# A change to a kernel

A Trainium2 kernel in raw Bass. Each change is traced through the code before it is run; then its result is given, and at the end why.

## The inputs

From the reference program:

~~~python
D_MODEL = 1024
BATCH = 1
SEQ = 512
DEPTH = 2
DEC_BATCH = 8
DEC_SEQ = 1
PAST_LEN = 1024
PAGE_SIZE = 128
HEAD_DIM = 64
N_FOX_HEADS = 8
N_RET_HEADS = 8
FOX_WIDTH = N_FOX_HEADS * HEAD_DIM
RET_WIDTH = N_RET_HEADS * HEAD_DIM
EVEN_IN = 3 * FOX_WIDTH + N_FOX_HEADS + 4 * RET_WIDTH
CONV_WIDTH = 3
D_FF = 2816
Q_BLOCK = 128
RET_CHUNK = 128
RET_ANGLE_BASE = 10000.0
N_EVEN = (DEPTH + 1) // 2
N_ODD = DEPTH // 2
N_MOD = 9
DEEPNORM_ALPHA = (2.0 * DEPTH) ** 0.25
DEEPNORM_BETA = (8.0 * DEPTH) ** -0.25
LN_EPS = 1e-5
GN_EPS = 1e-6
kernel_name = "fox_retnet_shortconv_macaron_deepnorm_adaln_step"
_drawn_inputs = setup_inputs
def setup_inputs(seed: int = 0) -> dict:
    key = jax.random.key(seed)
    k = jax.random.split(key, 24)
    def nrm(kk, shape, scale):
        return jax.random.normal(kk, shape, jnp.float32) * scale
    n_pages = PAST_LEN // PAGE_SIZE
    used = DEC_BATCH * n_pages
    n_phys = used + max(1, used // 4)
    page_table = jax.random.permutation(k[0], n_phys)[:used].reshape(DEC_BATCH, n_pages).astype(jnp.int32)
    d = D_MODEL
    return {
        "x_prompt": nrm(k[1], (BATCH, SEQ, d), 1.0),
        "x_sample": nrm(k[2], (DEC_BATCH, DEC_SEQ, d), 1.0),
        "cache_k": nrm(k[3], (N_EVEN, n_phys, PAGE_SIZE, N_FOX_HEADS, HEAD_DIM), 1.0),
        "cache_v": nrm(k[4], (N_EVEN, n_phys, PAGE_SIZE, N_FOX_HEADS, HEAD_DIM), 1.0),
        "cache_logf": jax.nn.log_sigmoid(3.0 + nrm(k[5], (N_EVEN, n_phys, PAGE_SIZE, N_FOX_HEADS), 1.0)),
        "state_ret": nrm(k[6], (N_EVEN, DEC_BATCH, N_RET_HEADS, HEAD_DIM, HEAD_DIM), 0.5),
        "state_conv": nrm(k[7], (N_ODD, DEC_BATCH, CONV_WIDTH - 1, d), 1.0),
        "page_table": page_table,
        "c_prompt": nrm(k[8], (BATCH, d), 1.0),
        "c_sample": nrm(k[9], (DEC_BATCH, d), 1.0),
        "w_ada": nrm(k[10], (DEPTH, d, N_MOD * d), 0.5 * d ** -0.5),
        "b_ada": nrm(k[11], (DEPTH, N_MOD * d), 0.01),
        "w_ffn_in": nrm(k[12], (DEPTH, 2, d, 2 * D_FF), d ** -0.5),
        "w_ffn_out": nrm(k[13], (DEPTH, 2, D_FF, d), DEEPNORM_BETA * D_FF ** -0.5),
        "ln_g": 1.0 + nrm(k[14], (DEPTH, 3, d), 0.01),
        "ln_b": nrm(k[15], (DEPTH, 3, d), 0.01),
        "w_in_even": nrm(k[16], (N_EVEN, d, EVEN_IN), d ** -0.5),
        "b_forget": 3.0 + nrm(k[17], (N_EVEN, N_FOX_HEADS), 0.5),
        "w_out_even": nrm(k[18], (N_EVEN, d, d), DEEPNORM_BETA * d ** -0.5),
        "w_in_odd": nrm(k[19], (N_ODD, d, 3 * d), d ** -0.5),
        "conv_w": nrm(k[20], (N_ODD, CONV_WIDTH, d), CONV_WIDTH ** -0.5),
        "w_out_odd": nrm(k[21], (N_ODD, d, d), DEEPNORM_BETA * d ** -0.5),
    }
def setup_inputs(seed=0):
    import zlib
    import numpy as np
    out = dict(_drawn_inputs(seed))
    spreads = {}
    factors = {'cache_k': 3.452, 'cache_logf': 23.76}
    for name, (base, spread) in spreads.items():
        noise = np.random.default_rng([zlib.crc32(name.encode()), seed]).standard_normal(out[name].shape)
        drawn = base * np.exp(spread * noise) if base else spread * noise
        out[name] = __import__('jax').numpy.asarray(drawn.astype(out[name].dtype))
    for name, factor in factors.items():
        out[name] = (out[name] * factor).astype(out[name].dtype)
    return out
~~~

## The kernel

This version passes the check below. Parts that the changes do not touch are left out, as marked.

~~~python
import concourse.bass as bass
from concourse import mybir
from contextlib import ExitStack
import numpy as np
D = 1024
KT = D // 128
SEQ = 512
NS = 8
HP, HS = SEQ // 2, NS // 2
HT = HP + HS
NTOK = SEQ + NS
DFF = 2816
FT = DFF // 128
FH = FT // 2
NSUB = 6
MT = 3 * KT
# ... lines 17 to 27 left out
LAG = 4
CENTRE = 1
MODULATE_AT = 6
NADA = 8
ADA_W = 256
# ... lines 33 to 38 stand in the diff
EVEN, ODD = 1, 4
CH_IN = {0: 2 * FT, 1: 28, 2: 2 * FT, 3: 2 * FT, 4: 24, 5: 2 * FT}
CH_OUT = {0: 2 * KT, 1: KT, 2: 2 * KT, 3: 2 * KT, 4: KT, 5: 2 * KT}
# ... lines 42 to 48 stand in the diff
    return ([(m, g) for m in ADAS[n] for g in range(GATE_GROUP)]
            + [(m, g) for m in ADAS[n] for g in range(GATE_GROUP, GROUPS)])
def turned_before(m, part):
    n = max(i for i in range(m) if m in ADAS[i])
    return groups_before(n) + ada_order(n).index((m, (GATE_GROUP if part == 0 else GROUPS) - 1)) + 1
def pieces_at(n):
    places = {0: (), 1: ((5, END), (5,)) * KT, 2: ((4, 8, END), (4, 8)) * KT}[len(ADAS[n])]
    slots = [(s, t) for s, ts in enumerate(places) for t in ts]
    at = {}
# ... lines 58 to 62 left out
def host_tables():
    p = np.arange(128)
    f = np.float32
    ident = np.eye(128, dtype=f)
# ... lines 67 to 90 left out
    four_parts = np.zeros((128, 9), f)
    for r in range(9):
        four_parts[r::32, r] = 1
    res = np.concatenate([ident, ones, ones / D, p[:, None].astype(f), gdec, tail.reshape(128, 32),
# ... lines 95 to 113 left out
def build_step(nc, a, out, last=NSUB):
# ... lines 115 to 122 left out
    with ctx:
        top = [(nc.sbuf_base + 31) // 32 * 32]
        def region(size):
            at = top[0]
# ... lines 127 to 129 left out
        def put(name, shape, dt, at):
            return nc.alloc_sbuf_tensor_at(name, shape, dt, offset=at)
# ... lines 132 to 139 left out
        R_H = region(2 * 4 * KT * NTOK)
        h_hi = put("h_hi", [128, KT, 2, HT], F32R, R_H)
        h_lo = put("h_lo", [128, KT, 2, HT], F32R, R_H + 4 * KT * NTOK)
        R_HID = region(2 * 4 * FT * NTOK)
# ... lines 144 to 148 left out
        R_ADA = region(4 * 4096)
        ada_w = put("ada_w", [128, NADA, KT // 2, ADA_W], F32, R_H)
        ada_sums = put("ada_sums", [128, 2, ADA_W], F32, R_ADA + 3 * 4096)
        R_TMP = region(5 * 4 * NTOK)
# ... lines 153 to 164 stand in the diff
        silu_a = put("silu_a", [128, 2, 2, HT], F32, R_TMP)
        gated = put("gated", [128, 2, 2, HT], F32, R_TMP + 8 * NTOK)
        tile_sum = put("tile_sum", [128, 2, HT], F32, R_TMP)
        mean = put("mean", [128, 2, HT], F32, R_TMP)
        shift = put("shift", [128, 2, HT], F32, R_TMP + 4 * NTOK)
# ... lines 170 to 172 left out
        res = new("res", [128, 1710])
        ident, ones, mean_w = res[:, 0:128], res[:, 128:256], res[:, 256:384]
# ... lines 175 to 180 left out
        four_parts = res[:, 1701:1710]
        unit = res[:, 1637:1701].rearrange("p (b c) -> p b c", b=8)
        own_head = res[:, 421:485].rearrange("p (h c) -> p h c", h=8)[:, :, 0:1]
        params = new("params", [128, 4 * 128])
        c_t = new("c_t", [128, KT, 9])
        c_act = new("c_act", [128, KT, 32])
        mod = new("mod", [128, 3, MT, 9])
        root_try = new("root_try", [128, 1])
        mod_b = new("mod_b", [128, KT, 9])
        samp8 = new("samp8", [128, 8])
        samp_t = new("samp_t", [128, KT, 8])
        eps_ln = new("eps_ln", [128, 1])
        LN_G, LN_B, CONV_W, C_AT = 144, 192, 256, 280
# ... lines 194 to 259 left out
        ps = ctx.enter_context(nc.psum_tensor("ps", [128, 8, 512], F32))
        def pair(q):
            return ps[:, 2 * q:2 * q + 2, 0:HT]
        consts_in = sem("consts_in")
        rows_in = sem("rows_in")
        x_rows_in = sem("x_rows_in")
        eps_ready = sem("eps_ready")
        params_t = sem("params_t")
        params_ready = sem("params_ready")
        c_ready = sem("c_ready")
        cond_ready = sem("cond_ready")
        x_t = sem("x_t")
        x_copied = sem("x_copied")
# ... lines 273 to 279 left out
        ada_used = sem("ada_used")
        mod_steps = sem("mod_steps")
# ... lines 282 to 297 left out
        first_full = [sem(f"first_full{k}") for k in range(6)]
# ... lines 299 to 307 left out
        rows_made = sem("rows_made")
        rows_copied = sem("rows_copied")
        c_blank = sem("c_blank")
        ada_turned = sem("ada_turned")
# ... lines 312 to 336 left out
        def is_first(i):
            return isinstance(i, int) and i == 0
        def turned_at(n, g):
            second = n in (2, 5)
            if g < GATE_GROUP:
                return (7, ADA_W + 72 + g * 18) if second else (6, g * 18)
            return (6, 144 + (g - GATE_GROUP) * 18) if second else (7, ADA_W + (g - GATE_GROUP) * 18)
# ... lines 344 to 355 left out
        ffn_in = {n: w_view(a["w_ffn_in"][n // 3, (n % 3) // 2]) for n in FFN}
# ... lines 357 to 362 left out
        def first_view(n, k):
            if n in FFN:
                return ffn_in[n][:, :, k * DFF:k * DFF + 128]
# ... lines 366 to 373 stand in the diff
                centre_tile(eng, t, part)
        def centre_tile(eng, t, part):
            eng.tensor_tensor(x[:, t], x[:, t], mean[:, :, :], ALU.subtract).then_inc(centred[part], 1)
# ... lines 377 to 386 stand in the diff
                                   ).then_inc(samp_mod, 1)
                pool.wait_ge(samp_mod, KT * n + t + 1)
                pool.tensor_tensor(h32[:, t, :, HP:HT], two(samp_t[:, t]), two(mod[:, m, t, 1:9]), ALU.add
# ... lines 390 to 393 left out
        def _(sp):
            def chunk(c, k, src, kt):
                if not (isinstance(c, int) and c < 2):
                    sp.wait_ge(chunk_cut, c - 1)
                sp.dma_start(raw[:, k, 0:kt, :], src).then_inc(raw_full[k], 16)
# ... lines 399 to 401 left out
            def first_chunk(n):
                if n < last:
                    chunk(chunks_before(n), 0, first_view(n, 0), KT)
            def piece(n, q):
# ... lines 406 to 412 stand in the diff
            def even_loads(chunk):
                c0 = chunks_before(EVEN)
# ... lines 415 to 428 left out
                sp.dma_start(page_row[:, :], a["page_table"].rearrange("b g -> (b g)").unsqueeze(0)).then_inc(ev("ids_in"), 16)
# ... lines 430 to 480 left out
                sp.wait_ge(ev("ret_state_ready"), 2)
# ... lines 482 to 488 stand in the diff
                     (1, 64, a["ln_b"].rearrange("l s (r c) -> (l s r) c", c=128)),
                     (2, 0, a["conv_w"].rearrange("o j (r c) -> (o j r) c", c=128)),
                     (2, 24, a["c_prompt"].rearrange("b (r c) -> (b r) c", c=128)),
                     (2, 32, a["c_sample"].rearrange("b (r c) -> (b r) c", c=128)),
# ... lines 493 to 520 stand in the diff
                        if s == 2 * KT - 4:
                            early_chunk(n)
                        chunk(chunks_before(n, True) + s, k, ffn_out[n][:, k * FH:(k + 1) * FH, m * 128:(m + 1) * 128], FH)
                        if s >= 2:
                            ahead = min(total, NADA // 2 * (s - 1) if s < 4 else NADA + (0, 3, 5)[len(ADAS[n])] * (s - 3) // 2)
# ... lines 526 to 534 left out
                else:
                    def body(i):
                        for j in range(2):
                            for k in range(3):
                                q = 3 * j + k
                                chunk(chunks_before(n) + i * 6 + q, q % 2,
                                      odd_in[:, :, bass.ds(i * 256 + (j * 128 + k * D), 128)], KT)
                    for q in range(2, 6):
                        at = q // 3 * 128 + q % 3 * D
# ... lines 544 to 548 left out
                def body(i):
                    for k in range(2):
                        chunk(chunks_before(n, True) + i * 2 + k, k, mixer_out[n][:, :, bass.ds((i * 2 + k) * 128, 128)], KT)
# ... lines 552 to 571 left out
                sp.wait_ge(ev("tails_stored"), 32)
# ... lines 573 to 578 stand in the diff
                pool.memset(later[:, :, NPG - 1:NPG], 0.0).then_inc(ev("later_ready"), 1)
                for g in range(NPG - 2, -1, -1):
                    pool.wait_ge(ev("later_ready"), NPG - 1 - g)
                    pool.tensor_tensor(later[:, :, g:g + 1], later[:, :, g + 1:g + 2], past[:, :, g + 1:g + 2], ALU.add
# ... lines 583 to 587 left out
            pool.memset(c_act[:, :, :], 0.0).then_inc(c_blank, 1)
            pool.memset(eps_ln[:, :], LN_EPS / ALPHA ** 2).then_inc(eps_ready, 1)
            pool.memset(eps_gn[:, :], GN_EPS).then_inc(eps_ready, 1)
# ... lines 591 to 602 left out
                    def body(i):
                        for k in range(2):
                            cut(chunks_before(n, second) + i * 2 + k, k, kt)
# ... lines 606 to 633 left out
        def _(pe):
            def product(c, k, q, kt, hi, lo, kt0=0, start=True, stop=True, between=None):
                pe.wait_ge(chunk_cut, c + 1)
                for t in range(kt):
                    if between:
                        between(t)
                    for step, (w, v) in enumerate(((w_hi, hi), (w_hi, lo), (w_lo, hi))):
                        for half in range(2):
                            mm = pe.matmul(ps[:, 2 * q + half, 0:HT], w[:, k, t, :], v[:, kt0 + t, half, :],
                                           start=start and t == 0 and step == 0,
# ... lines 644 to 650 stand in the diff
                bank, at = turned_at(m, g)
                for u in range(2):
                    mm = pe.matmul(ps[:, bank, at + u * 9:at + u * 9 + 9], ada_sums[:, i % 2, u * 128:(u + 1) * 128], four_parts,
                                   start=True, stop=True)
                mm.then_inc(ada_turned, 1)
            def piece(n, q, bank):
                if q % 2 == 0:
                    pe.wait_ge(ada_full[q // 2 % (NADA // 2)], (2 * groups_before(n) + q) // NADA * 32 + 32)
                for t in range(KT // 2):
                    at = q % 2 * (KT // 2) + t
                    mm = pe.matmul(ps[32 * t:32 * t + 32, bank, 0:ADA_W], c_act[:, at, :], ada_w[:, q % NADA, t, :],
                                   start=at < KT // 2, stop=at >= KT // 2)
                mm.then_inc(ada_used, 1)
# ... lines 664 to 674 left out
            def first_products(n, q0, q1):
# ... lines 676 to 683 stand in the diff
                            pe.wait_ge(h_lo_done, KT * n + t + 1)
                        hi, lo = (second_hi, second_lo) if k else (w_hi[:, 0], w_lo[:, 0])
                        for step, (w, v) in enumerate(((hi, h_hi), (hi, h_lo), (lo, h_hi))):
                            for half in range(2):
                                mm = pe.matmul(ps[:, 2 * q + half, 0:HT], w[:, t, :], v[:, t, half, :],
# ... lines 689 to 719 stand in the diff
                    pe.wait_ge(x_copied, t - 1)
                for j in range(4):
                    mm = pe.transpose(ps[:, 2 + t % 2, j * 128:(j + 1) * 128], x_rows[:, j, t * 128:(t + 1) * 128], ident)
                mm.then_inc(x_t, 1)
# ... lines 724 to 733 stand in the diff
                    mm = pe.matmul(ps[:, 4 + half, 0:HT], mean_w, tile_sum[:, half, :], start=True, stop=True)
                mm.then_inc(half_summed, 1)
            def norm_sums(n):
                after = range(GROUPS * len(ADAS[n]) - AFTER, GROUPS * len(ADAS[n])) if ADAS[n] else ()
# ... lines 738 to 758 left out
            def even_pe():
                c0 = chunks_before(EVEN)
                def body(i):
# ... lines 762 to 767 stand in the diff
                pe.wait_ge(ev("pool_in"), 32)
# ... lines 769 to 976 left out
                def body(i):
                    for j in range(2):
                        for k in range(3):
                            if is_first(i) and j == 0 and k < 2:
                                continue
                            m, q = i * 2 + j, 3 * j + k
                            if k == 0 and not is_first(i):
                                pe.wait_ge(ev("conv_steps"), m * 12 - 13)
                            if k == 1 and not (is_first(i) and j == 0):
                                pe.wait_ge(ev("cg_copied"), m)
                            if k == 2 and not (is_first(i) and j == 0):
                                pe.wait_ge(ev("conv_steps"), m * 12 - 9)
                            product(c0 + i * 6 + q, q % 2, ((1, 3)[j], 0, 2)[k], KT, h_hi, h_lo)
# ... lines 990 to 992 left out
            def tails():
                pe.wait_ge(ev("conv_steps"), 12 * KT + 1)
                pe.transpose(ps[:, 7, 0:128], tail_s[:, :, :, :].rearrange("p b j t -> p (b j t)"), ident)
                pe.transpose(ps[0:2 * KT, 7, 128:256], tail_p[:, :, :].rearrange("p j t -> p (j t)"), ident).then_inc(ev("tails_t"), 1)
# ... lines 997 to 1003 left out
            for n in range(last):
                if n in FFN:
                    f0 = FT * ffns_before(n)
                    def body(i):
                        for j in range(2):
                            for k in range(2):
                                if is_first(i) and j == 0:
# ... lines 1011 to 1022 stand in the diff
                    now = pieces_at(n)
                    def between(s, t):
                        if s == 0 and (0, t) in now and 0 in now[0, t]:
                            pe.wait_ge(gate_done, f0 + FT)
                        pieces(n, now.get((s, t), ()))
                    def body(i):
                        for j in range(2):
                            for k in range(2):
                                s = i * 4 + 2 * j + k
                                if k == 0 and not (n == 0 and is_first(i)):
                                    pe.wait_ge(drained, 2 * (KT * n + i * 2 + j - 1))
                                if s == 1:
                                    pe.wait_ge(hid_lo_done, f0 + FT)
                                product(chunks_before(n, True) + s, k, j, FH, hid_hi, hid_lo,
                                        kt0=k * FH, start=k == 0, stop=k == 1, between=lambda t: between(s, t))
                                if (i, j, k) == (EARLY // 2, 0, 0):
                                    shift_sums(n)
                                between(s, END)
                                last_turn(n, s)
                    second_product(n, body)
                else:
                    if n == EVEN:
                        even_pe()
                        hi, lo = h_hi, h_lo
                    else:
                        odd_pe()
                        hi, lo = mix_hi, mix_lo
                    def body(i):
                        for k in range(2):
                            pe.wait_ge(drained, 2 * (KT * n + i * 2 + k - 1))
                            product(chunks_before(n, True) + i * 2 + k, k, k, KT, hi, lo,
                                    between=mixed_ready if n == ODD and (i, k) == (0, 0) else None)
                            if (i, k) == (EARLY // 2, 0):
                                shift_sums(n)
                            if n == ODD and (i, k) == (0, 0):
                                tails()
# ... lines 1059 to 1075 left out
        def _(act):
# ... lines 1077 to 1080 left out
            def norm_act(n):
                act.wait_ge(mean_done, n + 1)
                act.activation(mean[:, :, :], pair(2), ACT.Identity).then_inc(mean_ready, 1)
# ... lines 1084 to 1088 left out
                act.wait_ge(eps_ready, 2)
                act.activation(dev, dev, ACT.Sqrt, bias=eps_ln[:, :]).then_inc(dev_done, 1)
                for i in after_groups(n)[1:]:
                    group_sums(n, i)
# ... lines 1093 to 1099 stand in the diff
                               bias=params[:, LN_B + n * KT + t:LN_B + n * KT + t + 1]).then_inc(ln_done, 1)
            def affine(n):
# ... lines 1102 to 1104 left out
                for t in range(KT):
                    if n + 1 == last:
                        act.wait_ge(normed, KT * n + t + 1)
# ... lines 1108 to 1119 stand in the diff
                    act.wait_ge(h32_samp, KT * n + t + 1)
                    act.activation(h_hi[:, t], h32[:, t], ACT.Identity).then_inc(h_hi_done, 1)
            def cut(n, c, k, kt, chunks=1):
# ... lines 1123 to 1125 left out
                act.activation(w_hi[:, k, 0:kt, :], raw[:, k, 0:kt, :], ACT.Identity).then_inc(hi_cut, chunks)
            def early_cut(n):
                if n + 1 < last:
                    act.wait_ge(early_full, 16 * (n + 1))
                    act.activation(early_hi[:, :, :], early_raw[:, :, :], ACT.Identity).then_inc(early_hi_cut, 1)
            def even_act():
                c0 = chunks_before(EVEN)
                def body(i, more=True):
                    for k in range(2):
                        m = i * 2 + k
                        if more:
                            cut(EVEN, c0 + m + 2, k, KT)
                        else:
                            act.wait_ge(chunk_used, c0 + m + 1)
                        tile = proj[:, bass.ds(m, 1)].rearrange("p a c -> p (a c)")
                        act.activation(tile[:, 0:SEQ].rearrange("p (h c) -> p h c", h=2), ps[:, 2 * k:2 * k + 2, 0:HP],
                                       ACT.Identity).then_inc(ev("copied"), 1)
                        act.activation(tile[:, SEQ:NTOK].rearrange("p (h c) -> p h c", h=2), ps[:, 2 * k:2 * k + 2, HP:HT],
                                       ACT.Identity).then_inc(ev("copied"), 1)
# ... lines 1145 to 1240 left out
                act.activation(hn_dev[:, :].rearrange("p (h c) -> p h c", h=2), ps[0:NH, 0:2, 0:HT], ACT.Sqrt,
                               bias=eps_gn[0:NH, :]).then_inc(ev("hn_dev_done"), 1)
# ... lines 1243 to 1280 left out
            def second_product(n):
# ... lines 1282 to 1285 left out
                def body(i):
                    for u in range(2 * per_tile):
# ... lines 1288 to 1305 left out
                        if i >= EARLY // 2 and tile_ends:
                            t = i * 2 + u // per_tile
                            if t == EARLY:
                                act.wait_ge(half_summed, n + 1)
                                act.activation(shift[:, :, :], pair(2), ACT.Identity, scale=KT / EARLY).then_inc(shift_ready, 1)
                            if t == KT - 1:
                                act.activation(root_try[:, :], eps_ln[:, :], ACT.Sqrt)
                            squares(n, SQUARES_WITH[t])
                act.wait_ge(chunk_used, c0)
                if n == EVEN:
# ... lines 1316 to 1329 stand in the diff
                               ACT.Identity).then_inc(x_copied, 1)
# ... lines 1331 to 1345 stand in the diff
                if n in FFN:
                    f0 = FT * ffns_before(n)
                    def body(i, final):
                        for j in range(2):
                            c = chunks_before(n) + i * 4 + 2 * j
                            kt = next_tiles(n, False) if final and j else KT
                            cut(n, c + 2, 0, kt)
                            if not (n == 0 and is_first(i)):
                                act.wait_ge(gate_done, f0 + i * 2 + j - 1)
                            act.activation(silu_a[:, j], pair(2 * j), ACT.Silu).then_inc(silu_done, 1)
# ... lines 1356 to 1361 stand in the diff
                    with act.Fori(1, FT // 2 - 1) as i:
                        body(i, False)
                    body(FT // 2 - 1, True)
# ... lines 1365 to 1371 left out
            for j in range(4):
                for g in range(2):
                    act.wait_ge(y_t, 2 * j + g + 1)
                    act.activation(y_rows[:, j, g * 512:(g + 1) * 512], ps[:, 2 + g, :], ACT.Identity).then_inc(y_copied, 1)
            act.wait_ge(y_t, 9)
            act.activation(ys_rows[:, :].rearrange("p (g c) -> p g c", g=2), ps[0:NS, 4:6, :], ACT.Identity).then_inc(y_copied, 1)
        @block.vector
# ... lines 1379 to 1409 stand in the diff
                dve.tensor_scalar(v, v, (0.5 if n in FFN else 1.0) / ALPHA, None, ALU.mult).then_inc(mod_steps, 1)
            def modulate(n):
                for t in range(KT):
                    if n:
# ... lines 1414 to 1419 stand in the diff
                            + (t if t < CENTRE else t - CENTRE) + 1)
                dve.tensor_tensor(x[:, t], x[:, t], pair(2), ALU.mult).then_inc(normed, 1)
            def low(n, t):
                dve.wait_ge(h_hi_done, KT * n + t + 1)
                dve.tensor_tensor(h_lo[:, t], h32[:, t], h_hi[:, t].bitcast(F32), ALU.subtract).then_inc(h_lo_done, 1)
            def residual(n, i, j, q):
# ... lines 1426 to 1430 left out
                dve.scalar_tensor_tensor(xt[:, :, 0:HP], ps[:, 2 * q:2 * q + 2, 0:HP], g[:, 0:1], xt[:, :, 0:HP],
                                         ALU.mult, ALU.add).then_inc(drained, 1)
# ... lines 1433 to 1435 left out
                dve.tensor_tensor(xt[:, :, HP:HT], xt[:, :, HP:HT], samp8[:, :].rearrange("p (h c) -> p h c", h=2),
                                  ALU.add).then_inc(samp_added, 1)
                s0 = (KT - 1) * n + t
# ... lines 1439 to 1461 left out
                def body(i):
                    for j in range(2):
                        product_done(i, j)
                        residual(n, i, j, j)
# ... lines 1466 to 1502 left out
            def chain(instruction):
# ... lines 1504 to 1509 stand in the diff
                chain(dve.tensor_copy(page_f[:, :], page_ids[:, :]))
# ... lines 1511 to 1514 left out
                dve.tensor_tensor(lf_a[:, 0:4, :], ps[:, 7, 0:4 * NH].rearrange("p (j h) -> p j h", j=4),
                                  b_fg[:, :].unsqueeze(1).to_broadcast([128, 4, NH]), ALU.add).then_inc(ev("fg_z"), 1)
                dve.tensor_tensor(lf_a[0:NS, 4, :], ps[0:NS, 7, 4 * NH:5 * NH], b_fg[0:NS, :], ALU.add).then_inc(ev("fg_z"), 1)
# ... lines 1518 to 1526 left out
                dve.tensor_tensor(sm["col"][0:NS, :].rearrange("p (b h) -> p b h", b=NS),
                                  logf[0:NS, 4:5, :].to_broadcast([NS, NS, NH]), delta, ALU.mult).then_inc(ev("lfnd_ready"), 1)
# ... lines 1529 to 1684 left out
            def odd_dve():
# ... lines 1686 to 1690 left out
                def body(i):
                    for j in range(2):
                        m = i * 2 + j
                        s0 = m * 12 + 1
# ... lines 1695 to 1710 left out
                        dve.scalar_tensor_tensor(z_s[:, :], old[1], w[1], z_s[:, :], ALU.mult, ALU.add).then_inc(steps, 1)
                        dve.wait_ge(steps, s0 + 7)
                        dve.scalar_tensor_tensor(z_s[:, :], old[0], w[0], z_s[:, :], ALU.mult, ALU.add).then_inc(steps, 1)
                        dve.wait_ge(steps, s0 + 8)
# ... lines 1715 to 1726 left out
            dve.wait_ge(params_t, 1)
            for k, r in ((0, 128), (1, 112), (2, 96), (3, 128)):
# ... lines 1729 to 1737 stand in the diff
                    def body(i):
                        for j in range(2):
                            dve.wait_ge(chunk_used, chunks_before(n) + i * 4 + 2 * j + 2)
                            dve.wait_ge(silu_done, f0 + i * 2 + j + 1)
                            if not (n == 0 and is_first(i)):
                                dve.wait_ge(hid_hi_done, f0 + i * 2 + j - 1)
                            dve.tensor_tensor(gated[:, j], silu_a[:, j], pair(2 * j + 1), ALU.mult).then_inc(gate_done, 1)
                            dve.wait_ge(hid_hi_done, f0 + i * 2 + j + 1)
                            m = bass.ds(i * 2 + j, 1)
# ... lines 1747 to 1752 stand in the diff
                    (even_dve if n == EVEN else odd_dve)()
                    residuals(n, lambda i, j: dve.wait_ge(chunk_used, chunks_before(n, True) + i * 2 + j + 1))
# ... lines 1755 to 1785 left out
~~~

## The check

Each version is built for the chip and then run in the instruction-level simulator with its race detector on. The run must end, and the outputs must be finite and agree with the reference within bounds. A version can fail by a data race, a semaphore race, a deadlock, NaN or inf, wrong values, a read of memory that it has not written, or a refusal by the build. The simulator fills memory that was never written with NaN and refuses most reads of bytes that still belong to an earlier tile. The race detector takes semaphore waits and drains, with what follows from them, as order. Queue order serves between TensorE's matmuls and transposes, except in the row-tile case below; on another engine it does not order a compute instruction's write after an earlier compute instruction's read, whatever the distance. It also counts as data races, when nothing orders them, two engines on one PSUM bank and 32-partition quadrant, reads included; two matmuls from different row tiles of one tiling mode into one bank and quadrant; and two Pool instructions in which different Q7 cores both read or both write the same 16 partitions, the cores being counted from each operand's start partition. A wait on an engine's compute instruction covers its earlier compute instructions. Most reads of SBUF or PSUM bytes last written under another tensor's name are refused, padding included.

## Change 1, to the kernel above

~~~diff
--- before.py
+++ after.py
@@ -33,6 +33,7 @@
 GROUPS = MT * 128 // ADA_W
 GATE_GROUP = 2 * D // ADA_W
 AFTER = GROUPS - GATE_GROUP
+FIRST_LAG = 3
 ADAS = {0: (1, 2), 1: (), 2: (3,), 3: (4, 5), 4: (), 5: ()}
 END = FH
 FFN = (0, 2, 3, 5)
@@ -42,7 +43,7 @@
 def chunks_before(n, second=False):
     return sum(CH_IN[i] + CH_OUT[i] for i in range(n)) + (CH_IN[n] if second else 0)
 def mod_steps_before(n):
-    return 4 + 7 * (n - 1) if n else 0
+    return 7 * n
 def groups_before(n):
     return sum(GROUPS * len(ADAS[i]) for i in range(n))
 def ada_order(n):
@@ -153,12 +154,13 @@
         early_raw = put("early_raw", [128, KT, 128], F32, R_ADA)
         early_hi = put("early_hi", [128, KT, 128], F32R, R_ADA + 4096)
         early_lo = put("early_lo", [128, KT, 128], F32R, R_ADA + 8192)
-        ada_rows = put("ada_rows", [9, 4, 512], F32, R_TMP)
+        first_sums = put("first_sums", [128, GATE_GROUP, ADA_W], F32, R_TMP)
+        gate_sums = put("gate_sums", [128, 2, ADA_W], F32, R_TMP + 16 * NTOK)
         x_rows = put("x_rows", [128, 4, D], F32, R_H)
         p_rows = put("p_rows", [128, 4, 128], F32, R_H + 16384)
         s_rows = put("s_rows", [NS, D], F32, R_H + 16384 + 2048)
-        ada_first = put("ada_first", [128, 4, KT, 512], F32, R_HID + 4 * KT * NTOK)
-        ada_fifth = put("ada_fifth", [128, KT, 512], F32, R_ADA)
+        ada_first = put("ada_first", [128, GATE_GROUP, KT, ADA_W], F32, R_HID + 4 * KT * NTOK)
+        ada_gate = put("ada_gate", [128, 2, KT, ADA_W], F32, R_ADA)
         h32 = put("h32", [128, KT, 2, HT], F32, R_HID)
         y_rows = put("y_rows", [128, 4, D], F32, R_HID)
         ys_rows = put("ys_rows", [NS, D], F32, R_HID + 16384)
@@ -366,8 +368,17 @@
             return even_in[:, :, k * 128:(k + 1) * 128] if n == EVEN else odd_in[:, :, k * D:k * D + 128]
         def ada_view(n, count=1):
             return w_view(a["w_ada"][n // 3])[:, :, (n % 3) * MT * 128:(n % 3 + count) * MT * 128]
-        def first_ada(g):
-            return ada_fifth[:, :, :] if g == 4 else ada_first[:, g % 5]
+        def first_columns(i):
+            g = i % 2 * (GATE_GROUP // 2) + i // 2 if i < GATE_GROUP else i
+            return ada_view(0)[:, :, g * ADA_W:(g + 1) * ADA_W]
+        def first_ada(i):
+            return ada_gate[:, i - GATE_GROUP] if i in (GATE_GROUP, GATE_GROUP + 1) else ada_first[:, i % (GATE_GROUP + 2)]
+        def first_bank(i):
+            return 5 - i % 2 if i < GATE_GROUP else 7
+        def first_turned_at(i):
+            return (6 + i // 2 % 2, i % 2 * 18) if i < GATE_GROUP else (6, 36 + (i - GATE_GROUP) * 18)
+        def first_kept(i):
+            return first_sums[:, i] if i < GATE_GROUP else gate_sums[:, i % 2]
         def centre(eng, n, part):
             eng.wait_ge(mean_ready, n + 1)
             for t in range(*((0, CENTRE), (CENTRE, KT if n + 1 == last else KT - 1))[part]):
@@ -377,10 +388,10 @@
         two = lambda v: v.rearrange("p (h c) -> p h c", h=2)
         def modulate_samples(pool, n):
             m = n % 3
-            pool.wait_ge(mod_steps, mod_steps_before(n) + (5 if n else 2))
             if n == 0:
                 pool.wait_ge(x_copied, KT + 1)
             for t in range(KT):
+                pool.wait_ge(mod_steps, mod_steps_before(n) + (5 if n else 2 + t // 2))
                 if n:
                     pool.wait_ge(normed, KT * (n - 1) + t + 1)
                 pool.tensor_tensor(two(samp_t[:, t]), x[:, t, :, HP:HT], two(mod[:, m, KT + t, 1:9]), ALU.mult
@@ -406,7 +417,7 @@
                 if q < NADA:
                     sp.wait_ge(chunk_used, chunks_before(n, True))
                 else:
-                    sp.wait_ge(ada_used, MT + 2 * groups_before(n) + q - NADA + 1)
+                    sp.wait_ge(ada_used, GROUPS + 2 * groups_before(n) + q - NADA + 1)
                 half, (m, g) = q % 2 * (KT // 2), ada_order(n)[q // 2]
                 sp.dma_start(ada_w[:, q % NADA, :, :], ada_view(m)[:, half:half + KT // 2, g * ADA_W:(g + 1) * ADA_W]
                              ).then_inc(ada_full[q // 2 % (NADA // 2)], 16)
@@ -482,7 +493,12 @@
                 rp = out["ret_prompt"][0, 0].rearrange("(m t) d e -> t d m e", t=2)
                 for t in range(2):
                     store(sp, rp[t], ret_state[64 * t:64 * t + 64])
-            sp.dma_start(res[:, :], a["t_res"]).then_inc(consts_in, 16)
+            for lo, hi in ((0, 384), (1637, 1710)):
+                sp.dma_start(res[:, lo:hi], a["t_res"][:, lo:hi]).then_inc(consts_in, 16)
+            sp.dma_start(x_rows[:, :, :], a["x_prompt"][0].rearrange("(j p) n -> p j n", p=128)).then_inc(x_rows_in, 16)
+            sp.dma_start(s_rows[:, :], a["x_sample"][:, 0, :]).then_inc(x_rows_in, 16)
+            for k in range(2):
+                chunk(k, k, ffn_in[0][:, :, k * DFF:k * DFF + 128], KT)
             b_rows = a["b_ada"].rearrange("l (r c) -> (l r) c", c=128)
             parts = [(0, 0, b_rows[0:128]), (1, 0, b_rows[128:144]),
                      (1, 16, a["ln_g"].rearrange("l s (r c) -> (l s r) c", c=128)),
@@ -493,28 +509,25 @@
                      (3, 0, a["state_conv"].rearrange("o b j (r c) -> (o b j r) c", c=128))]
             for k, r, src in parts:
                 sp.dma_start(p_rows[r:r + src.shape[0], k, :], src).then_inc(rows_in, 16)
-            def first(g):
-                sp.dma_start(first_ada(g), ada_view(0)[:, :, g * 512:(g + 1) * 512]).then_inc(first_full[g], 16)
-            for g in range(2):
-                first(g)
-            sp.dma_start(x_rows[:, :, :], a["x_prompt"][0].rearrange("(j p) n -> p j n", p=128)).then_inc(x_rows_in, 16)
-            sp.dma_start(s_rows[:, :], a["x_sample"][:, 0, :]).then_inc(x_rows_in, 16)
-            for g in range(2, 4):
-                first(g)
-            for k in range(2):
-                chunk(k, k, ffn_in[0][:, :, k * DFF:k * DFF + 128], KT)
-            first(4)
-            sp.wait_ge(rows_made, 1)
-            first(5)
+            def first(i):
+                sp.dma_start(first_ada(i), first_columns(i)).then_inc(first_full[i // 2], 16)
+            for i in range(GATE_GROUP):
+                first(i)
             for n in range(last):
                 if n in FFN:
                     def body(i):
                         for k in range(2):
                             chunk(chunks_before(n) + i * 2 + k, k, ffn_in[n][:, :, bass.ds(i * 128 + k * DFF, 128)], KT)
-                    with sp.Fori(1, FT) as i:
+                    if n == 0:
+                        body(1)
+                        sp.wait_ge(rows_made, 2)
+                        for i in range(GATE_GROUP, GROUPS):
+                            first(i)
+                        sp.dma_start(res[:, 384:1637], a["t_res"][:, 384:1637]).then_inc(x_rows_in, 16)
+                    with sp.Fori(1 if n else 2, FT) as i:
                         body(i)
                     if n == 0:
-                        sp.wait_ge(rows_made, 6)
+                        sp.wait_ge(rows_made, GROUPS)
                     q, total = 0, 2 * GROUPS * len(ADAS[n])
                     for s in range(2 * KT):
                         m, k = s // 2, s % 2
@@ -573,6 +586,7 @@
         @block.gpsimd
         def _(pool):
             def even_pool():
+                pool.wait_ge(x_rows_in, 48)
                 pool.wait_ge(chunk_used, chunks_before(EVEN) + 28)
                 pool.wait_ge(ev("lf_past_ready"), 1)
                 past = lf_past[:, :, :, :].rearrange("p b h g -> p (b h) g")
@@ -644,7 +658,7 @@
                                            stop=stop and t == kt - 1 and step == 2)
                 mm.then_inc(chunk_used, 1)
             def turn_group(n, i):
-                pe.wait_ge(rows_copied, 6 + groups_before(n) + i + 1)
+                pe.wait_ge(rows_copied, GROUPS + groups_before(n) + i + 1)
                 m, g = ada_order(n)[i]
                 if m != n + 1 and g == GATE_GROUP:
                     pe.wait_ge(mod_steps, mod_steps_before(n + 1) + 1)
@@ -676,8 +690,12 @@
                 c = chunks_before(n)
                 pe.wait_ge(chunk_cut, c + 2)
                 second_hi, second_lo = (early_hi, early_lo) if n else (w_hi[:, 1], w_lo[:, 1])
-                for u in range(KT + LAG):
-                    for k, t, q in ((0, u, q0), (1, u - LAG, q1)):
+                lag = LAG if n else FIRST_LAG
+                for u in range(KT + lag):
+                    if n == 0 and u in (0, 2, 4):
+                        first_rows(u + 2)
+                        first_rows(u + 3)
+                    for k, t, q in ((0, u, q0), (1, u - lag, q1)):
                         if not 0 <= t < KT:
                             continue
                         if k == 0:
@@ -689,31 +707,34 @@
                                                start=t == 0 and step == 0, stop=t == KT - 1 and step == 2)
                         if t == KT - 1:
                             mm.then_inc(chunk_used, 1)
-                        if n == 0 and k == 0:
-                            first_rows(4 + t // 4, range(t % 4 * 2, t % 4 * 2 + 2))
-            pe.wait_ge(consts_in, 16)
-            pe.wait_ge(rows_in, 16 * 8)
+                    if n == 0 and u in (0, 2, 4):
+                        first_turned(u + 2)
+                        first_turned(u + 3)
+            def first_rows(i):
+                if i % 2 == 0:
+                    pe.wait_ge(first_full[i // 2], 32)
+                for t in range(KT):
+                    r = 32 * (t % 4)
+                    mm = pe.matmul(ps[r:r + 32, first_bank(i), 0:ADA_W], c_act[:, t, :], first_ada(i)[:, t, :],
+                                   start=t < KT // 2, stop=t >= KT // 2)
+                mm.then_inc(rows_made, 1)
+            def first_turned(i):
+                pe.wait_ge(rows_copied, i + 1)
+                if i in (4, 6):
+                    pe.wait_ge(mod_steps, i // 2)
+                bank, at = first_turned_at(i)
+                for u in range(2):
+                    mm = pe.matmul(ps[:, bank, at + u * 9:at + u * 9 + 9], first_kept(i)[:, u * 128:(u + 1) * 128], four_parts,
+                                   start=True, stop=True)
+                mm.then_inc(ada_used, 1)
+            def first_gates(t):
+                i = GATE_GROUP + t - 1
+                if GATE_GROUP < i <= GROUPS:
+                    first_turned(i - 1)
+                if GATE_GROUP <= i < GROUPS:
+                    first_rows(i)
+            pe.wait_ge(consts_in, 32)
             pe.matmul(ps[:, 4, 256:512], ident, res[:, 0:256], start=True, stop=True)
-            for k, r in ((0, 128), (1, 112), (2, 96), (3, 128)):
-                mm = pe.transpose(ps[:, 0, k * 128:k * 128 + r], p_rows[0:r, k, :], ident[0:r, 0:r])
-            mm.then_inc(params_t, 1)
-            def first_rows(g, tiles):
-                pe.wait_ge(first_full[g], 16)
-                for t in tiles:
-                    mm = pe.matmul(ps[0:9, (0, 1, 0, 1, 4, 5)[g], :], c_act[:, t, 0:9], first_ada(g)[:, t, :],
-                                   start=t == 0, stop=t == KT - 1)
-                if t == KT - 1:
-                    mm.then_inc(rows_made, 1)
-            def first_turned(g):
-                pe.wait_ge(rows_copied, g + 1)
-                for q in range(4 * g, 4 * g + 4):
-                    pe.transpose(ps[:, 6 if g < 4 else 7, q * 9:q * 9 + 9],
-                                 ada_rows[:, g % 4, (q % 4) * 128:(q % 4) * 128 + 128], ident[0:9, 0:9]).then_inc(ada_used, 1)
-            pe.wait_ge(cond_ready, 1)
-            first_rows(0, range(KT))
-            first_rows(1, range(KT))
-            first_turned(0)
-            first_turned(1)
             pe.wait_ge(x_rows_in, 32)
             for t in range(KT):
                 if t >= 2:
@@ -724,10 +745,16 @@
             for t in range(KT):
                 mm = pe.transpose(ps[:, 4, t * 8:t * 8 + 8], s_rows[:, t * 128:(t + 1) * 128], ident[0:8, 0:8])
             mm.then_inc(x_t, 1)
-            first_rows(2, range(KT))
-            first_rows(3, range(KT))
-            first_turned(2)
-            first_turned(3)
+            pe.wait_ge(rows_in, 16 * 8)
+            for k, r in ((0, 128), (1, 112), (2, 96), (3, 128)):
+                mm = pe.transpose(ps[:, 0, k * 128:k * 128 + r], p_rows[0:r, k, :], ident[0:r, 0:r])
+            mm.then_inc(params_t, 1)
+            pe.wait_ge(cond_ready, 1)
+            pe.wait_ge(x_copied, KT + 1)
+            first_rows(0)
+            first_rows(1)
+            first_turned(0)
+            first_turned(1)
             def shift_sums(n):
                 pe.wait_ge(summed, (KT - 1) * n + EARLY)
                 for half in range(2):
@@ -762,6 +789,7 @@
                     for k in range(2):
                         pe.wait_ge(ev("copied"), 2 * (i * 2 + k - 1))
                         product(c0 + i * 2 + k, k, k, KT, h_hi, h_lo)
+                pe.wait_ge(x_rows_in, 48)
                 first_products(EVEN, 0, 1)
                 pe.wait_ge(mod_steps, mod_steps_before(EVEN + 2))
                 body(1)
@@ -1011,12 +1039,14 @@
                                     continue
                                 if not (n == 0 and is_first(i)):
                                     pe.wait_ge(gate_done if k else silu_done, f0 + i * 2 + j - 1)
-                                product(chunks_before(n) + i * 4 + 2 * j + k, k, 2 * j + k, KT, h_hi, h_lo)
+                                gates = n == 0 and is_first(i) and k == 0
+                                if n == 0 and is_first(i) and k == 1:
+                                    pe.wait_ge(mod_steps, mod_steps_before(1))
+                                product(chunks_before(n) + i * 4 + 2 * j + k, k, 2 * j + k, KT, h_hi, h_lo,
+                                        between=first_gates if gates else None)
                     first_products(n, 0, 1)
-                    if n == 0:
-                        first_turned(4)
-                        first_turned(5)
-                    pe.wait_ge(mod_steps, mod_steps_before(n + 1))
+                    if n:
+                        pe.wait_ge(mod_steps, mod_steps_before(n + 1))
                     loop(pe, True, FT // 2, body)
                     pe.wait_ge(hid_lo_done, f0 + FH)
                     pe.wait_ge(silu_done, f0 + FT - 1)
@@ -1093,7 +1123,7 @@
             def after_groups(n):
                 return range(GROUPS * len(ADAS[n]) - AFTER, GROUPS * len(ADAS[n])) if ADAS[n] else ()
             def group_sums(n, i):
-                act.wait_ge(ada_used, MT + 2 * groups_before(n) + 2 * i + 2)
+                act.wait_ge(ada_used, GROUPS + 2 * groups_before(n) + 2 * i + 2)
                 act.activation(ada_sums[:, i % 2, :], ps[:, group_bank(n, i), 0:ADA_W], ACT.Identity).then_inc(rows_copied, 1)
             def affine_tile(n, t):
                 act.activation(x[:, t], x[:, t], ACT.Identity, scale=params[:, LN_G + n * KT + t:LN_G + n * KT + t + 1],
@@ -1108,12 +1138,16 @@
                     affine_tile(n, t)
             def modulate_act(n):
                 m = n % 3
-                act.wait_ge(mod_steps, mod_steps_before(n) + (5 if n else 2))
                 if n:
-                    act.wait_ge(ada_used, MT + 2 * groups_before(n))
+                    act.wait_ge(mod_steps, mod_steps_before(n) + 5)
+                    act.wait_ge(ada_used, GROUPS + 2 * groups_before(n))
                 for t in range(KT):
                     if n:
                         act.wait_ge(normed, KT * (n - 1) + t + 1)
+                    elif t % 2 == 0:
+                        copy_rows(t)
+                        copy_rows(t + 1)
+                        act.wait_ge(mod_steps, 2 + t // 2)
                     act.activation(h32[:, t, :, 0:HP], x[:, t, :, 0:HP], ACT.Identity, scale=mod[:, m, KT + t, 0:1],
                                    bias=mod[:, m, t, 0:1]).then_inc(h32_done, 1)
                     act.wait_ge(h32_done, KT * n + t + 1)
@@ -1316,14 +1350,13 @@
                     act.wait_ge(ev("cat_lo"), 10)
                 for i in range(KT // 2):
                     body(i)
-            act.wait_ge(c_ready, 1)
-            act.wait_ge(c_blank, 1)
-            act.activation(c_act[:, :, 0:9], c_t[:, :, :], ACT.Silu).then_inc(cond_ready, 1)
-            def copy_rows(g):
-                act.wait_ge(rows_made, g + 1)
-                act.activation(ada_rows[:, g % 4, :], ps[0:9, (0, 1, 0, 1, 4, 5)[g], :], ACT.Identity).then_inc(rows_copied, 1)
-            copy_rows(0)
-            copy_rows(1)
+            def copy_rows(i):
+                act.wait_ge(rows_made, i + 1)
+                if i >= GATE_GROUP + 2:
+                    act.wait_ge(ada_used, i - 1)
+                act.activation(first_kept(i), ps[:, first_bank(i), 0:ADA_W], ACT.Identity).then_inc(rows_copied, 1)
+            act.wait_ge(eps_ready, 1)
+            act.activation(root_try[:, :], eps_ln[:, :], ACT.Silu)
             for t in range(KT):
                 act.wait_ge(x_t, t + 1)
                 act.activation(x[:, t, :, 0:HP], ps[:, 2 + t % 2, :].rearrange("p (h c) -> p h c", h=2),
@@ -1331,15 +1364,14 @@
             act.wait_ge(x_t, KT + 1)
             act.activation(x[:, :, :, HP:HT], ps[:, 4, 0:64].rearrange("p (t h c) -> p t h c", t=KT, h=2),
                            ACT.Identity).then_inc(x_copied, 1)
-            copy_rows(2)
+            act.wait_ge(c_ready, 1)
+            act.wait_ge(c_blank, 1)
+            act.activation(c_act[:, :, 0:9], c_t[:, :, :], ACT.Silu).then_inc(cond_ready, 1)
             act.wait_ge(x_copied, KT + 1)
             for k in range(2):
                 cut(0, k, k, KT)
-            copy_rows(3)
             modulate_act(0)
-            copy_rows(4)
-            copy_rows(5)
-            act.wait_ge(ada_used, MT)
+            act.wait_ge(ada_used, GATE_GROUP)
             for n in range(last):
                 if n - 1 in (EVEN, ODD):
                     act.wait_ge(*((ev("kv_stored"), 32) if n - 1 == EVEN else (ev("tails_stored"), 32)))
@@ -1356,6 +1388,9 @@
                             cut(n, c + 3, 1, kt)
                             act.wait_ge(gate_done, f0 + i * 2 + j + 1)
                             act.activation(hid_hi[:, bass.ds(i * 2 + j, 1)].rearrange("p a h c -> p (a h) c"), gated[:, j], ACT.Identity).then_inc(hid_hi_done, 1)
+                            if n == 0 and is_first(i) and j == 0:
+                                for g in range(GATE_GROUP, GROUPS):
+                                    copy_rows(g)
                     body(0, False)
                     if n:
                         affine(n - 1)
@@ -1379,31 +1414,34 @@
         def _(dve):
             def modulation(n):
                 m, s0 = n % 3, mod_steps_before(n)
-                if n:
-                    dve.wait_ge(ada_turned, turned_before(n, 0))
-                else:
-                    dve.wait_ge(ada_used, 2 * KT)
+                dve.wait_ge(ada_turned, turned_before(n, 0))
                 add_bias(n, 0, 2 * KT)
                 dve.wait_ge(mod_steps, s0 + 1)
                 shift_m, scale_m = mod[:, m, 0:KT], mod[:, m, KT:2 * KT]
                 dve.tensor_scalar(scale_m, scale_m, 1.0, None, ALU.add).then_inc(mod_steps, 1)
                 dve.wait_ge(mod_steps, s0 + 2)
-                if n:
-                    g, b = (params[:, v + (n - 1) * KT:v + n * KT].unsqueeze(2).to_broadcast([128, KT, 9]) for v in (LN_G, LN_B))
-                    dve.tensor_tensor(mod_b[:, :, :], scale_m, b, ALU.mult).then_inc(mod_steps, 1)
-                    dve.wait_ge(mod_steps, s0 + 3)
-                    dve.tensor_tensor(scale_m, scale_m, g, ALU.mult).then_inc(mod_steps, 1)
-                    dve.tensor_tensor(shift_m, shift_m, mod_b[:, :, :], ALU.add).then_inc(mod_steps, 1)
+                g, b = (params[:, v + (n - 1) * KT:v + n * KT].unsqueeze(2).to_broadcast([128, KT, 9]) for v in (LN_G, LN_B))
+                dve.tensor_tensor(mod_b[:, :, :], scale_m, b, ALU.mult).then_inc(mod_steps, 1)
+                dve.wait_ge(mod_steps, s0 + 3)
+                dve.tensor_tensor(scale_m, scale_m, g, ALU.mult).then_inc(mod_steps, 1)
+                dve.tensor_tensor(shift_m, shift_m, mod_b[:, :, :], ALU.add).then_inc(mod_steps, 1)
+            def first_modulation(p):
+                dve.wait_ge(ada_used, 2 * p + 2)
+                dve.wait_ge(mod_steps, 1)
+                bias = params[:, 0:MT].rearrange("p (s q) -> p s q", s=3)[:, 0:2, 2 * p:2 * p + 2]
+                dve.tensor_tensor(mod[:, 0].rearrange("p (s q) c -> p s q c", s=3)[:, 0:2, 2 * p:2 * p + 2],
+                                  ps[:, 6 + p % 2, 0:36].rearrange("p (s q c) -> p s q c", s=2, q=2),
+                                  bias.unsqueeze(3).to_broadcast([128, 2, 2, 9]), ALU.add).then_inc(mod_steps, 1)
             def add_bias(n, q0, q1):
                 bias = params[:, n * MT + q0:n * MT + q1].unsqueeze(2).to_broadcast([128, q1 - q0, 9])
-                bank, at = turned_at(n, q0 * 128 // ADA_W) if n else (6 if q0 < 2 * KT else 7, 9 * q0)
+                bank, at = turned_at(n, q0 * 128 // ADA_W) if n else first_turned_at(GATE_GROUP)
                 dve.tensor_tensor(mod[:, n % 3, q0:q1], ps[:, bank, at:at + 9 * (q1 - q0)].rearrange("p (q c) -> p q c", c=9),
                                   bias, ALU.add).then_inc(mod_steps, 1)
             def gate(n):
                 if n:
                     dve.wait_ge(ada_turned, turned_before(n, 1))
                 else:
-                    dve.wait_ge(ada_used, MT)
+                    dve.wait_ge(ada_used, GROUPS)
                 add_bias(n, 2 * KT, MT)
                 dve.wait_ge(mod_steps, mod_steps_before(n + 1) - 1)
                 v = mod[:, n % 3, 2 * KT:MT]
@@ -1414,6 +1452,8 @@
                         normalise_tile(n - 1, t)
                     if t:
                         low(n, t - 1)
+                    if n == 0 and t % 2 == 0:
+                        first_modulation(t // 2)
                 low(n, KT - 1)
             def normalise_tile(n, t):
                 dve.wait_ge(centred[t >= CENTRE], (CENTRE if t < CENTRE else KT - CENTRE) * n
@@ -1504,6 +1544,7 @@
                 link(instruction)
                 rest()
             def even_dve():
+                dve.wait_ge(x_rows_in, 48)
                 dve.wait_ge(ev("fg_cut"), 1)
                 dve.tensor_tensor(fg_lo[:, :, :], w_fg[:, :, :], fg_hi[:, :, :].bitcast(F32), ALU.subtract).then_inc(ev("fg_cut"), 1)
                 dve.wait_ge(ev("pool_in"), 32)
@@ -1729,9 +1770,9 @@
                 dve.tensor_copy(params[:, k * 128:k * 128 + r], ps[:, 0, k * 128:k * 128 + r]).then_inc(params_ready, 1)
             dve.wait_ge(params_ready, 4)
             dve.tensor_copy(c_t[:, :, :], params[:, C_AT:C_AT + 72].rearrange("p (b t) -> p t b", b=9)).then_inc(c_ready, 1)
-            modulation(0)
+            scale_bias = params[:, KT:2 * KT]
+            dve.tensor_scalar(scale_bias, scale_bias, 1.0, None, ALU.add).then_inc(mod_steps, 1)
             modulate(0)
-            gate(0)
             for n in range(last):
                 if n in FFN:
                     f0 = FT * ffns_before(n)
@@ -1747,6 +1788,8 @@
                             dve.tensor_tensor(hid_lo[:, m].rearrange("p a h c -> p (a h) c"), gated[:, j],
                                               hid_hi[:, m].rearrange("p a h c -> p (a h) c").bitcast(F32),
                                               ALU.subtract).then_inc(hid_lo_done, 1)
+                            if n == 0 and is_first(i) and j == 0:
+                                gate(0)
                     loop(dve, n == 0, FT // 2, body)
                     residuals(n, lambda i, j: dve.wait_ge(chunk_used, chunks_before(n, True) + i * 4 + 2 * j + 2))
                 else:
~~~

### Trace

1. Hunks in order.
 - FIRST_LAG = 3. `mod_steps_before` becomes 7n.
 - `first_sums` and `gate_sums` replace `ada_rows` in R_TMP. `ada_first` and `ada_gate` are reshaped in R_HID and R_ADA.
 - Helpers map group i to columns, slot, bank and kept row.
 - `modulate_samples` waits per tile pair. The `ada_used` base goes from MT to GROUPS.
 - SP: `res` comes in three pieces, the last one on `x_rows_in`. The load order changes; groups 8..11 go after chunks 2 and 3.
 - Pool, PE and DVE wait for `x_rows_in` 48 in the even layer.
 - PE: new `first_rows`, `first_turned`, `first_gates`. Banks 4 to 7.
 - Act: `copy_rows` moves into `modulate_act`, and into body 0 for gates.
 - DVE: `first_modulation`, the scale bias, and a late `gate(0)`.

2. Sizes. GROUPS = 12, GATE_GROUP = 8, NTOK = 520. R_TMP has 10400 bytes. `first_sums` takes 0..8192 and `gate_sums` takes 8320..10368. `silu_a` is 0..4160 and `gated` 4160..8320, so `gate_sums` is clear of both. `ada_first` is 65536 bytes from 16640, ending at 82176 of 91520. `ada_gate` is 16384 bytes, exactly R_ADA. All fit.

3. Slots of the loads. Groups 0..7 use `ada_first` 0..7, groups 8 and 9 use `ada_gate`, and 10 and 11 use `i % 10` = 0 and 1. Those two overwrite slots read by `first_rows(0)` and `first_rows(1)`; SP has `wait_ge(rows_made, 2)` first. Each `first_full[i // 2]` takes two DMAs, and PE waits for the full 32. Slots 0 and 1 lie at R_HID 16640..33024, beyond `h32` (0..16640). If `hid_hi` starts R_HID, they meet only tiles 8 and up, written several iterations after `first_rows(11)`.

4. Startup. PE waits `consts_in` 32, which covers ident, ones, mean_w, unit and four_parts. X transposes use banks 2 and 3, samples bank 4, params bank 0. Can rows(1) write bank 4 while Act reads it? PE waits `x_copied` KT+1 first. Can `first_products` hit bank 0 while DVE copies params? `cond_ready` follows `c_ready`, which follows `params_ready` 4. `h_hi` overlaps `x_rows` and the first 256 bytes of `p_rows`; Act writes it after `x_t` 9 and `c_ready`. `h_lo` follows `h_hi_done`. The early Silu of `eps_ln` waits `eps_ready` 1, whose first increment belongs to the `eps_ln` memset.

5. `first_rows` arithmetic. `c_act[:, t, :]` has 32 columns, blanks zeroed by Pool (`c_blank` before Act's write). Tiles t and t+4 accumulate in quadrant t%4, with start on t<4. The Trainium skill's PSUM page says the zero region is per bank and quadrant, so the four open groups do not disturb one another. They are column tiles with full K, not different row tiles. All 128 partitions are written before Act reads them, and `four_parts` adds the quarters.

6. Ordering of groups. i=0 takes g=0 (shift tiles 0,1) and i=1 takes g=4 (scale tiles 0,1). Pair p lands in bank 6+p%2, columns 0..36, as (s, q, c). `first_modulation` reads just that, with bias `[:, 0:2, 2p:2p+2]`. The scale bias already has its 1 added, guarded by `mod_steps` 1. The bias operand has three free dims with step 0 last; the engine takes 3-D patterns beyond the partition, and only one input is in PSUM. Values match the old ps + bias + 1 up to rounding.

7. Run the pipeline. Before products: rows 0,1, turned 0,1, `ada_used` 2. DVE at t=0 makes `mod_steps` 2; Act and Pool wait 2 for tiles 0,1.
 - u=0: rows(2) and rows(3) reuse banks 5 and 4 after `rows_copied` 1 and 2. Product 0 needs only low(0), which DVE does before `first_modulation(1)`. turned(2) waits `rows_copied` 3, which Act reaches at t=2 after tile 1. `ada_used` 4.
 - u=2: rows 4,5. Product 2 needs `mod_steps` 3, available. turned(4) rewrites bank 6 after `mod_steps` 2, so DVE's pair-0 read is done.
 - u=4: turned(6) rewrites bank 7 after `mod_steps` 3. Its copy comes at Act t=6, after tile 5, which needs `mod_steps` 4: `ada_used` 6, already there.
 - u=6: tile 6 needs `mod_steps` 5, from `ada_used` 8, done at u=4.
 - u=10: only k=1, t=7. No cycle.

8. `silu_a` and `gated` over `first_sums`: Act waits `ada_used` GATE_GROUP = 8, so PE has read every row. DVE writes `gated` only after `silu_done` 1.

9. Gates. The product with j=1, k=0 uses banks 4,5 and chunk 2. t=1 gives rows(8); t=2 turned(8), rows(9); t=3 turned(9), rows(10); t=4 turned(10), rows(11); t=5 turned(11). Does rows(8) in bank 7 collide with DVE's pair-3 read? Product tile 6 already depended on `mod_steps` 5. rows(9) reuses bank 7 after `rows_copied` 9, waited in turned(8). `gate_sums` slot 0 is reused at i=10 after `ada_used` 9, and slot 1 at i=11 after 10. Columns 36..108 of bank 6 are what `first_turned_at(8)` plus 72 gives `add_bias`.

10. Does the late gate deadlock? Act reaches `copy_rows(8)` after cutting chunks 2 and 3, loaded by SP before its `rows_made` wait, and after `gate_done` 1, which needs only the first two products. DVE then waits `ada_used` 12, which PE reaches without DVE. The k=1 product uses banks 6,7 and waits `mod_steps` 7; the gate makes 6 then 7. This closes. SP then loads chunk 4 after `chunk_cut` 3, which is reachable.

11. Counts afterwards. `first_turned` adds 12 to `ada_used`, `copy_rows` 12 to `rows_copied`, and `mod_steps` ends layer 0 at 1+4+2 = 7. Later layers add 5+2. The changed bases agree, and `rows_made` reaches 12 before SP overwrites R_ADA with `early_raw` or begins `ada_w` loads.

12. `res[:, 384:1637]` arrives late. The third increment of `x_rows_in` is issued only after `rows_made` 2, later than PE's wait for 32, so it cannot meet that wait. Pool, PE and DVE each wait 48 in the even layer; Act's use of even products follows PE's wait. Any earlier reader in left-out lines cannot be seen.

13. Weighing: no fault is found. The riskiest access is the reuse of banks 6 and 7 around DVE's `first_modulation`; `if i in (4, 6): pe.wait_ge(mod_steps, i // 2)` closes it, and `pe.wait_ge(mod_steps, mod_steps_before(1))` closes the later product. The remaining risk is an unseen reader of the late `res` columns. The forecast is a pass.

Verdict before the run: it passes the check (chance of passing: 86 in 100).

### Result

The version passed the check. It also gave the right result on a Trainium2 chip.

## Why change 1 passed

A near version deadlocked:

~~~text
DeadlockException: Deadlock detected!
simulate(): machine quiescent with 46 timeline(s) still parked — deadlock:
  core 0 I-12788: parked on SemWait { wait: SyncWait { sync_type: semaphore, id: 124, ant_name: Some("gate_done"), wait_mode: sem_ge_imm, wait_value: Some(1), wait_reg: None }, receive_overhead_ns: 8 }
  core 0 I-14584: parked on SemWait { wait: SyncWait { sync_type: semaphore, id: 121, ant_name: Some("ada_used"), wait_mode: sem_ge_imm, wait_value: Some(12), wait_reg: None }, receive_overhead_ns: 7 }
[cut]
~~~

From that version to this one:

~~~diff
--- before.py
+++ after.py
@@ -1774,5 +1774,4 @@
             dve.tensor_scalar(scale_bias, scale_bias, 1.0, None, ALU.add).then_inc(mod_steps, 1)
             modulate(0)
-            gate(0)
             for n in range(last):
                 if n in FFN:
@@ -1790,4 +1789,6 @@
                                               hid_hi[:, m].rearrange("p a h c -> p (a h) c").bitcast(F32),
                                               ALU.subtract).then_inc(hid_lo_done, 1)
+                            if n == 0 and is_first(i) and j == 0:
+                                gate(0)
                     loop(dve, n == 0, FT // 2, body)
                     residuals(n, lambda i, j: dve.wait_ge(chunk_used, chunks_before(n, True) + i * 4 + 2 * j + 2))
~~~

The place most easily broken is where the vector engine makes the layer 0 gates. `gate(0)` opens with `dve.wait_ge(ada_used, GROUPS)`, which is 12. The last four counts come from `first_turned(8)` to `first_turned(11)`, and each waits `pe.wait_ge(rows_copied, i + 1)`. The scalar engine makes those copies in body 0, after `act.wait_ge(gate_done, f0 + i * 2 + j + 1)`, which is 1 at j = 0. So the vector engine must issue its first `gated` product before it waits for the gates. The line `if n == 0 and is_first(i) and j == 0:` followed by `gate(0)` does this, after `gate_done` and `hid_lo_done` of j = 0.

The near version called `gate(0)` straight after `modulate(0)`. Its message shows `gate_done` parked at 1, likely the scalar engine's wait, and `ada_used` parked at 12, likely the gate's wait. The copies need `gate_done`, `gate_done` came after the gate, and the gate needed the copies.

In this version the tensor engine reaches group 11 during the chunk 2 product, without waiting for the gate. Only the following k = 1 product waits, through `pe.wait_ge(mod_steps, mod_steps_before(1))`, which is 7. The rule, that engines waiting on each other in a circle never move, comes from the code, and the message confirms it.

The trace in hindsight. The forecast was right. Step 10 decided it: it asked whether the late gate deadlocks and ran `copy_rows(8)`, `gate_done` 1, `ada_used` 12 and `mod_steps` 7 in the right order. Step 9 supplied the order of groups 8 to 11. Step 13 ranked the reuse of banks 6 and 7 as riskiest, while the near version shows a break at the place of step 10. Step 3 ("If `hid_hi` starts R_HID") and step 12 (earlier readers of the late `res` columns) rested on left-out lines; the pass shows no fault from either in the simulator, and the chip run gave the right result.

To carry over. When a change moves copies or waits of one engine behind another engine's first loop result, check that the second engine gives that result before it waits for anything the copies feed. Follow the circle through every engine with the first-trip semaphore values.
